# A change to a kernel

A Trainium2 kernel in Tile for eight cores. Each change is traced through the code before it is run; then its result is given, and at the end why.

## The inputs

From the reference program:

~~~python
D_MODEL = 1024
BATCH = 1
SEQ = 512
DEPTH = 1
HEAD_DIM = 64
FOX_HEADS = 8
SWA_Q_HEADS = 8
SWA_KV_HEADS = 2
SWA_GROUP = SWA_Q_HEADS // SWA_KV_HEADS
WINDOW = 128
Q_BLOCK = 128
D_FF = 2816
ROPE_THETA = 10000.0
RMS_EPS = 1e-6
FOX_WIDTH = FOX_HEADS * HEAD_DIM
SWA_Q_WIDTH = SWA_Q_HEADS * HEAD_DIM
SWA_KV_WIDTH = SWA_KV_HEADS * HEAD_DIM
IN_SPLIT_SIZES = (FOX_WIDTH, FOX_WIDTH, FOX_WIDTH, FOX_HEADS, SWA_Q_WIDTH, SWA_KV_WIDTH, SWA_KV_WIDTH, D_MODEL, D_MODEL)
IN_COLS = sum(IN_SPLIT_SIZES)
kernel_name = "hybrid_fox_swa_sink_macaron"
_drawn_inputs = setup_float32
def setup_float32(seed: int = 0) -> dict:
    key = jax.random.key(0)
    ks = jax.random.split(key, 20)
    f32 = jnp.float32
    def dense(k, fan_in, fan_out):
        return jax.random.normal(k, (DEPTH, fan_in, fan_out), f32) * fan_in ** -0.5
    def gain(k):
        return 1.0 + 0.05 * jax.random.normal(k, (DEPTH, D_MODEL), f32)
    return {
        "x": jax.random.normal(ks[0], (BATCH, SEQ, D_MODEL), f32),
        "ffn1_pre_g": gain(ks[1]),
        "ffn1_post_g": gain(ks[2]),
        "ffn1_w_gate": dense(ks[3], D_MODEL, D_FF),
        "ffn1_w_up": dense(ks[4], D_MODEL, D_FF),
        "ffn1_w_down": dense(ks[5], D_FF, D_MODEL),
        "mix_pre_g": gain(ks[6]),
        "mix_post_g": gain(ks[7]),
        "w_in": dense(ks[8], D_MODEL, IN_COLS),
        "fox_forget_bias": 1.0 + 3.0 * jax.random.uniform(ks[9], (DEPTH, FOX_HEADS), f32),
        "swa_sinks": 0.5 * jax.random.normal(ks[10], (DEPTH, SWA_Q_HEADS), f32),
        "w_branch_fox": dense(ks[11], FOX_WIDTH, D_MODEL),
        "w_branch_swa": dense(ks[12], SWA_Q_WIDTH, D_MODEL),
        "w_out": dense(ks[13], D_MODEL, D_MODEL),
        "ffn2_pre_g": gain(ks[14]),
        "ffn2_post_g": gain(ks[15]),
        "ffn2_w_gate": dense(ks[16], D_MODEL, D_FF),
        "ffn2_w_up": dense(ks[17], D_MODEL, D_FF),
        "ffn2_w_down": dense(ks[18], D_FF, D_MODEL),
    }
def setup_float32(seed=0):
    import zlib
    import numpy as np
    out = dict(_drawn_inputs(seed))
    spreads = {}
    factors = {'swa_sinks': 8.0, 'ffn2_post_g': 3.62}
    for name, (base, spread) in spreads.items():
        noise = np.random.default_rng([zlib.crc32(name.encode()), seed]).standard_normal(out[name].shape)
        drawn = base * np.exp(spread * noise) if base else spread * noise
        out[name] = __import__('jax').numpy.asarray(drawn.astype(out[name].dtype))
    for name, factor in factors.items():
        out[name] = (out[name] * factor).astype(out[name].dtype)
    return out
def setup_inputs():
    return {k: jnp.asarray(v).astype(jnp.bfloat16) for k, v in setup_float32(0).items()}
~~~

## The kernel

This version passes the check below. Parts that the changes do not touch are left out, as marked.

~~~python
import numpy as np
from concourse import bass, mybir
ACT = mybir.ActivationFunctionType
ALU = mybir.AluOpType
AX = mybir.AxisListType
BF = mybir.dt.bfloat16
F32 = mybir.dt.float32
CORES = ("core_a", "core_b", "hbm")
P = 128
D, KT = 1024, 8
NQ, T, TO = 4, 128, 16
FF, FP = 352, 384
EPS = 1e-6
def input_shard_spec():
    spec = {}
    for n in ("ffn1", "ffn2"):
        spec[n + "_w_gate"] = (None, None, CORES)
        spec[n + "_w_up"] = (None, None, CORES)
        spec[n + "_w_down"] = (None, CORES, None)
    spec["w_branch_fox"] = (None, None, CORES)
    spec["w_branch_swa"] = (None, None, CORES)
    spec["w_out"] = (None, CORES, None)
# ... lines 23 to 30 left out
class Streams:
    def __init__(self):
        self.live, self.free, self.done, self.n = [], {}, {}, 0
        self.queue, self.held = [], False
        self.slots = {"mm": [0.0] * 4, "sc": [0.0] * 2, "tr": [0.0], "st": [0.0]}
# ... lines 36 to 44 left out
    def spawn(self, gen, t=0.0):
        self.live.append([t, self.n, gen])
        self.n += 1
    def run(self):
        parked = []
        while self.live or parked or self.queue:
            self.live.sort(key=lambda s: (s[0], s[1]))
            if self.queue and not self.held:
                pe = self.free.get("PE", 0.0)
                best = min(self.queue, key=lambda e: (max(pe, e[0][0]), e[1]))
                at = max(pe, best[0][0])
                if not self.live or at <= self.live[0][0]:
                    self.queue.remove(best)
                    best[0][0] = at
                    self.live.insert(0, best[0])
                    self.held = True
            if not self.live:
                raise RuntimeError("streams wait for events nobody sets: %s" % [p[1] for p in parked])
# ... lines 63 to 69 left out
            if kind == "at":
                cur[0] = max(cur[0], what[1])
            elif kind == "spawn":
                self.spawn(what[1], cur[0])
            elif kind == "get":
# ... lines 75 to 77 left out
            elif kind == "put":
# ... lines 79 to 84 left out
                self.held = False
            elif kind == "set":
                self.done[what[1]] = cur[0]
                for p in [p for p in parked if p[1] == what[1]]:
                    parked.remove(p)
                    p[0][0] = max(p[0][0], cur[0])
                    self.live.append(p[0])
            elif kind == "wait":
                if what[1] in self.done:
                    cur[0] = max(cur[0], self.done[what[1]])
                else:
                    self.live.remove(cur)
                    parked.append((cur, what[1]))
            else:
                start = max(cur[0], self.free.get(kind, 0.0))
                self.free[kind] = start + what[1]
                cur[0] = start + what[1] + what[2]
def V(n, c=1.04):
    return ("DVE", 70 + n * c, 170.0)
def A(n):
    return ("ACT", 75 + n * 0.833, 200.0)
def G(n):
    return ("POOL", n, 100.0)
def M(n, cols=T, lat=200.0):
    return ("PE", n * max(29.0, cols / 1.95 + 2.5), lat)
def NET(kb):
    return ("NET", kb * 22.7, 650.0)
def kernel(tc, ins, outs):
    nc = tc.nc
    out = outs[0]
    rope_d = nc.inline_tensor(rope_const())
    E = mybir.EngineType
    with (
        tc.sbuf_pool(name="persist", bufs=1) as per,
        tc.sbuf_pool(name="work", bufs=4) as wk,
        tc.psum_pool(name="ps", bufs=1) as ps,
    ):
        def mm_ps(shape):
            return ps.tile(shape, F32, name="mm", tag="mm", bufs=4)
        def sc_ps(shape, dt=F32):
            return ps.tile(shape, dt, name="sc", tag="sc", bufs=2)
        def tr_ps(shape, dt=BF):
            return ps.tile(shape, dt, name="tr", tag="tr", bufs=1)
        def st_ps(shape, dt=F32):
            return ps.tile(shape, dt, name="st", tag="st", bufs=1)
        Q = range(NQ)
        snd_rs = [per.tile([P, 8, P], BF, name=f"srs{q}") for q in Q]
        rcv_rs = [[per.tile([P, 8, P], BF, name=f"rrs{l}{q}") for q in Q] for l in range(3)]
        snd_ag = [[per.tile([P, P], BF, name=f"sag{l}{q}") for q in Q] for l in range(4)]
        rcv_ag = [[per.tile([P, 8, P], BF, name=f"rag{l}{q}") for q in Q] for l in range(4)]
        snd_o = [per.tile([P, P], BF, name=f"so{q}") for q in Q]
        rcv_o = [per.tile([P, 8, P], BF, name=f"ro{q}") for q in Q]
        shared = [t[:] for l in rcv_rs + rcv_ag for t in l] + [t[:] for t in rcv_o]
        gu = [[per.tile([P, KT, FP], BF, name=f"gu{l}{j}") for j in range(2)] for l in range(2)]
        wd = [per.tile([P, 3, D], BF, name=f"wd{l}") for l in range(2)]
        wp = per.tile([P, KT, 4, P], BF, name="wp")
        wv = per.tile([P, KT, 129], BF, name="wv")
        wb = per.tile([P, 8, P], BF, name="wb")
        wo = per.tile([P, D], BF, name="wo")
# ... lines 144 to 149 stand in the diff
        eps = per.tile([P, 1], F32, name="eps")
        ident = per.tile([P, P], BF, name="ident")
        swap = per.tile([P, P], BF, name="swap")
        ones = per.tile([P, P], BF, name="ones")
        maskc = per.tile([P, P], BF, name="maskc")
        maskpc = per.tile([P, 2 * P], F32, name="maskpc")
        tri = per.tile([P, P], F32, name="tri")
        qf = per.tile([P, 512], BF, name="qf")
        kf = per.tile([P, 512], BF, name="kf")
        qs = per.tile([P, 512], BF, name="qs")
        ks = per.tile([P, 512], BF, name="ks")
        vsb = per.tile([P, 4, P], BF, name="vsb")
        C = per.tile([P, 512], F32, name="C")
        nsk = per.tile([P, 2], F32, name="nsk")
        fbf = per.tile([P, 1], F32, name="fbf")
        gsig = [per.tile([P, 2, T], F32, name=f"gsig{q}") for q in Q]
        xres = [per.tile([P, P], F32, name=f"xres{q}") for q in Q]
        def load_gu(l, eng):
            n = ("ffn1", "ffn2")[l]
            for j, w in enumerate(("_w_gate", "_w_up")):
                for kk in (0, 4):
                    eng.dma_start(
                        out=gu[l][j][:, kk : kk + 4, 0:FF],
                        in_=ins[n + w][0].rearrange("(k p) f -> p k f", p=P)[:, kk : kk + 4, :],
                    )
        def load_wd(l, eng):
# ... lines 176 to 214 stand in the diff
            )
        nc.vector.memset(ident[:], 0.0)
        tri_fill(ident[:], ALU.not_equal, 1.0)
        nc.vector.memset(eps[:], EPS)
        nc.vector.memset(ones[:], 1.0 / D)
        for j in range(2):
            nc.vector.memset(gu[0][j][:, :, FF:FP], 0.0)
        nc.vector.memset(wd[0][96:128, 2, :], 0.0)
        nc.vector.memset(maskc[:], 0.0)
        tri_fill(maskc[:], ALU.is_ge, -1e38)
        nc.vector.memset(maskpc[:], 0.0)
        tri_fill(maskpc[:, 0:P], ALU.is_gt, -1e38, sign=-1)
        tri_fill(maskpc[:, P : 2 * P], ALU.is_ge, -1e38)
        nc.vector.memset(tri[:], -1.0)
        tri_fill(tri[:], ALU.is_ge, 0.0, sign=-1)
        for j in range(2):
            nc.gpsimd.memset(gu[1][j][:, :, FF:FP], 0.0)
        nc.gpsimd.memset(wd[1][96:128, 2, :], 0.0)
        for t in (qf, kf, qs, ks):
            nc.gpsimd.memset(t[64:128, :], 0.0)
        for b in (0, 64):
            nc.gpsimd.tensor_copy(swap[:, b : b + 32], ident[:, b + 32 : b + 64])
# ... lines 237 to 243 stand in the diff
            def a2a(dst, src):
                s = next(sems)
                inc = cc.remote_dma_broadcast_einops(
                    dst[:], src[:], remote_sem=s, rearrange="R p S f -> S p R f"
                )
                cc.wait_inc(s, inc, acquire=[dst[:]])
            def allgather(dst, src):
                s = next(sems)
                inc = cc.remote_dma_broadcast_einops(dst[:], src, remote_sem=s, repeat="R p f -> S p R f")
                cc.wait_inc(s, inc, acquire=[dst[:]])
            def gain(i):
                return gT[:, 8 * i : 8 * i + 8].unsqueeze(2).broadcast_to([P, 8, TO])
            def v3(ap):
# ... lines 257 to 284 stand in the diff
                yield M(1, 48)
                nc.vector.tensor_copy(gT[:, 8:48], g[:, 8:48])
                yield V(40)
                yield ("put", "st")
                for i in (1, 5):
# ... lines 290 to 296 stand in the diff
                yield G(500)
            def agr(l, q):
                ag = rcv_ag[l][q]
# ... lines 300 to 306 stand in the diff
                            pt[:, j, :], gu[l][w][:, k, P * j : P * j + P], rhs(k), start=k == 0, stop=k == KT - 1
                        )
                        if k in (3, 7):
                            yield M(4, lat=0.0)
                return pt
            def ffn(l, q, prio, src, post, nxt):
                tag = f"{l}{q}"
                yield ("wait", f"ag{src}{q}")
                yield ("get", "mm")
                yield ("lock", (prio, q))
# ... lines 317 to 329 stand in the diff
                    yield ("get", "mm")
                    pd = mm_ps([P, 2, T])
                    for e in range(2):
                        m = 2 * i + e
                        for j in range(3):
                            nc.tensor.matmul(
                                pd[:, e, :], wd[l][:, j, m * P : (m + 1) * P], hT[:, j, :], start=j == 0, stop=j == 2
                            )
                    yield M(6, lat=0.0)
# ... lines 339 to 350 stand in the diff
                    nc.scalar.activation(s[:], i[:], f, bias=b, scale=sc)
                    yield A(3 * T)
# ... lines 353 to 359 stand in the diff
                nc.vector.tensor_tensor(hT[:], cs[0][:], pu[:], ALU.mult)
# ... lines 361 to 366 stand in the diff
                yield ("PE", 0.0, 200.0)
                if i % 2:
                    nc.vector.tensor_copy(o, a)
                    yield V(2 * T)
                else:
                    nc.scalar.activation(o, a, ACT.Copy)
                    yield A(2 * T)
                yield ("put", "mm")
                yield ("set", ev)
            def rstd(src, name):
                sq = wk.tile([P, P], BF, name="sq", bufs=4)
                nc.scalar.activation(sq[:], src, ACT.Square)
                yield A(P)
                yield ("get", "st")
                st = st_ps([P, TO])
                for m in range(8):
                    nc.tensor.matmul(st[:], ones[:], sq[:, m * TO : (m + 1) * TO], start=m == 0, stop=m == 7)
                yield M(8, 32)
                r = wk.tile([P, TO], F32, name=name, bufs=4)
                nc.scalar.activation(r[:], st[:], ACT.Ln, bias=eps[:])
                yield A(TO)
                yield ("put", "st")
                nc.scalar.activation(r[:], r[:], ACT.Exp, scale=-0.5)
                yield A(TO)
                return r
            def prenorm(l, q, pre, ev):
                xg = wk.tile([P, P], F32, name="xg")
                nc.vector.tensor_tensor(v3(xg[:]), v3(xres[q][:]), gain(pre), ALU.mult)
                yield ("DVE", 203.0, 0.0)
                r = yield from rstd(xres[q][:], "r2")
                nc.vector.tensor_tensor(v3(snd_ag[l][q][:]), v3(xg[:]), bc(r[:]), ALU.mult)
                yield V(P)
                allgather(rcv_ag[l][q], snd_ag[l][q][:])
                yield NET(32)
                yield ("set", ev)
            def exchange(l, q, rs, post, nxt):
                for i in range(4):
                    yield ("wait", f"{rs}{i}")
                r = rcv_rs[l][q]
                a2a(r, snd_rs[q])
                yield NET(32)
                a4 = wk.tile([P, 4, P], BF, name="a4", bufs=3)
                a2 = wk.tile([P, 2, P], BF, name="a2")
                hs = wk.tile([P, P], F32, name="hs")
                hg = wk.tile([P, P], F32, name="hg")
                nc.vector.tensor_tensor(a4[:], r[:, 0:4, :], r[:, 4:8, :], ALU.add)
                yield V(512, 0.52)
                nc.vector.tensor_tensor(a2[:], a4[:, 0:2, :], a4[:, 2:4, :], ALU.add)
                yield V(256, 0.52)
                nc.vector.tensor_tensor(hs[:], a2[:, 0, :], a2[:, 1, :], ALU.add)
                yield V(P)
                nc.vector.tensor_tensor(v3(hg[:]), v3(hs[:]), gain(post), ALU.mult)
                yield ("DVE", 203.0, 0.0)
                r1 = yield from rstd(hs[:], "r1")
                nc.vector.tensor_tensor(v3(hg[:]), v3(hg[:]), bc(r1[:]), ALU.mult)
                yield V(P)
                if nxt is None:
                    yield from final(q, hg)
                    return
                nc.vector.tensor_tensor(xres[q][:], xres[q][:], hg[:], ALU.add)
                yield V(P)
                yield from prenorm(nxt, q, 2 * nxt, f"ag{nxt}{q}")
            def final(q, hg):
                nc.vector.tensor_tensor(snd_ag[3][q][:], xres[q][:], hg[:], ALU.add)
                yield V(P)
                rcv = rcv_ag[3][q]
                allgather(rcv, snd_ag[3][q][:])
                yield NET(32)
                yield ("get", "tr")
                tp = tr_ps([P, D])
                rk = wk.tile([P, 8, T], BF, name="agk", bufs=2)
                nc.vector.tensor_copy(
                    rk[:].rearrange("p k (r t) -> p r k t", t=TO), rcv[:].rearrange("p r (k t) -> p r k t", t=TO)
                )
                yield ("DVE", 400.0, 200.0)
                for m in range(8):
                    nc.tensor.transpose(tp[:, m * P : (m + 1) * P], rk[:, m, :], ident[:])
                yield M(8)
                ob = wk.tile([P, D], BF, name="ot", bufs=2)
                nc.vector.tensor_copy(ob[:, 0:512], tp[:, 0:512])
                yield V(512)
                nc.vector.tensor_copy(ob[:, 512:], tp[:, 512:])
                yield V(512)
                yield ("put", "tr")
                nc.sync.dma_start(out=out[0, T * q : T * q + T, :], in_=ob[:])
            def mixer(q):
                yield ("wait", f"ag1{q}")
                ag, rhs = rcv_ag[1][q], agr(1, q)
                agk = wk.tile([P, KT, T], BF, name="agk", bufs=2)
                nc.vector.tensor_copy(
                    agk[:].rearrange("p k (r t) -> p r k t", t=TO), ag[:].rearrange("p r (k t) -> p r k t", t=TO)
                )
                yield ("DVE", 400.0, 0.0)
                def ptile(i, dst):
                    for k in range(KT):
                        nc.tensor.matmul(dst, wp[:, k, i, :], rhs(k), start=k == 0, stop=k == KT - 1)
                        if k in (3, 7):
                            yield M(4, lat=0.0)
                yield ("get", "mm", 2)
                yield ("get", "sc")
                yield ("lock", (2, q))
                p1 = mm_ps([P, T])
                yield from ptile(1, p1[:])
                yield ("spawn", rope_part(q, p1))
                p0 = mm_ps([P, T])
                yield from ptile(0, p0[:])
                yield ("spawn", qk_part(q, p0))
                pv = sc_ps([P, 129])
                for k in range(KT):
                    nc.tensor.matmul(pv[:], agk[:, k, :], wv[:, k, :], start=k == 0, stop=k == KT - 1)
                    if k in (3, 7):
                        yield M(4, 129, lat=0.0)
                yield ("spawn", v_part(q, pv))
                yield ("unlock",)
                yield ("spawn", attn(q))
                yield ("get", "mm")
                yield ("lock", (2.5, q))
                pg = mm_ps([P, 2, T])
                for i in range(2):
                    yield from ptile(2 + i, pg[:, i, :])
                yield ("unlock",)
                yield ("spawn", gate_part(q, pg))
                yield ("wait", f"ago{q}")
                yield ("get", "mm", 2)
                yield ("lock", (3, q))
                ro = rcv_o[q]
                pa, pb = mm_ps([P, T]), mm_ps([P, T])
                for r in range(8):
                    nc.tensor.matmul(pa[:], wb[0:64, r, :], ro[0:64, r, :], start=r == 0, stop=r == 7)
                    nc.tensor.matmul(pb[:], wb[64:128, r, :], ro[64:128, r, :], start=r == 0, stop=r == 7)
                yield M(9)
                yield ("unlock",)
                ma = wk.tile([P, T], F32, name="ma", bufs=2)
                mb = wk.tile([P, T], F32, name="mb", bufs=2)
                mg = wk.tile([P, T], BF, name="mg")
                nc.vector.tensor_tensor(ma[:], pa[:], gsig[q][:, 0, :], ALU.mult)
                yield ("DVE", 203.0, 0.0)
                nc.vector.tensor_tensor(mb[:], pb[:], gsig[q][:, 1, :], ALU.mult)
                yield V(T)
                yield ("put", "mm", 2)
                nc.vector.tensor_tensor(mg[:], ma[:], mb[:], ALU.add)
                yield V(T)
                yield ("lock", (3, q))
                for i in range(4):
                    yield ("get", "mm")
                    pt = mm_ps([P, 2, T])
                    for e in range(2):
                        m = 2 * i + e
                        nc.tensor.matmul(pt[:, e, :], wo[:, m * P : (m + 1) * P], mg[:], start=True, stop=True)
                    yield M(2, lat=0.0)
                    yield ("spawn", scatter(i, pt, q, f"rsm{q}{i}"))
                yield ("unlock",)
                yield ("spawn", exchange(1, q, f"rsm{q}", 3, 2))
            def qk_part(q, p0):
                cs = slice(T * q, T * q + T)
                yield ("PE", 0.0, 200.0)
                nc.scalar.activation(qf[0:64, cs], p0[0:64, :], ACT.Copy, scale=0.125)
                yield A(T)
                nc.scalar.activation(kf[0:64, cs], p0[64:128, :], ACT.Copy)
                yield A(T)
                yield ("put", "mm")
                yield ("set", f"qk{q}")
            def rope_part(q, p1):
                cs = slice(T * q, T * q + T)
                yield ("PE", 0.0, 200.0)
                qk = wk.tile([P, T], BF, name="qk")
                nc.scalar.activation(qk[:], p1[:], ACT.Copy)
                yield A(T)
                rc = wk.tile([P, T], F32, name="rc", bufs=2)
                nc.vector.tensor_tensor(rc[:], p1[:], rope[:, 0, cs], ALU.mult)
                yield V(T)
                yield ("put", "mm")
                yield ("get", "sc")
                pr = sc_ps([P, T])
                nc.tensor.matmul(pr[:], swap[:], qk[:], start=True, stop=True)
                yield M(1)
                rs = wk.tile([P, T], F32, name="rs", bufs=2)
                nc.vector.tensor_tensor(rs[:], pr[:], rope[:, 1, cs], ALU.mult)
                yield V(T)
                yield ("put", "sc")
                nc.gpsimd.tensor_tensor(rc[:], rc[:], rs[:], ALU.add)
                yield G(430)
                nc.gpsimd.tensor_scalar(qs[0:64, cs], rc[0:64, :], 0.125, None, ALU.mult)
                yield G(300)
                nc.gpsimd.tensor_copy(ks[0:64, cs], rc[64:128, :])
                yield G(300)
                yield ("set", f"rope{q}")
            def v_part(q, pv):
                cs = slice(T * q, T * q + T)
                yield ("PE", 0.0, 200.0)
                z = wk.tile([P, 1], F32, name="z")
                e = wk.tile([P, 1], F32, name="e")
                lf = wk.tile([P, 1], F32, name="lf")
                nc.scalar.activation(e[:], pv[:, 128:129], ACT.Abs, bias=fbf[:])
                yield A(2)
                nc.vector.tensor_scalar(z[:], pv[:, 128:129], fbf[:], 0.0, ALU.add, ALU.min)
                nc.scalar.activation(e[:], e[:], ACT.Exp, scale=-1.0)
                yield A(2)
                nc.scalar.activation(e[:], e[:], ACT.Ln, bias=1.0)
                yield A(2)
                nc.scalar.activation(vsb[:, q, :], pv[:, 0:128], ACT.Copy)
                yield ("ACT", 190.0, 0.0)
                yield ("put", "sc")
                lb = wk.tile([P, P], F32, name="lb", bufs=2)
                nc.vector.tensor_tensor(lf[:], z[:], e[:], ALU.subtract)
                yield V(2)
                nc.vector.tensor_copy(lb[:], lf[:].broadcast_to([P, P]))
                yield V(128)
                yield ("get", "sc")
                cps = sc_ps([P, T])
                nc.tensor.matmul(cps[:], lb[:], tri[:], start=True, stop=True)
                yield M(4)
                if q == 0:
                    nc.vector.tensor_copy(C[:, cs], cps[:])
                else:
                    nc.vector.tensor_scalar(C[:, cs], cps[:], C[:, T * q - 1 : T * q], None, ALU.add)
# ... lines 583 to 588 stand in the diff
                nc.vector.tensor_scalar(g[:], pg[:], -40.0, None, ALU.max)
                yield V(2 * T)
                yield ("put", "mm")
                for f, b, s in ((ACT.Exp, 0.0, -1.0), (ACT.Ln, 1.0, 1.0), (ACT.Exp, 0.0, -1.0)):
                    nc.scalar.activation(g[:], g[:], f, bias=b, scale=s)
                    yield A(2 * T)
            def attn(q):
                for w in (f"qk{q}", f"rope{q}", f"C{q}"):
                    yield ("wait", w)
                qc = slice(P * q, P * q + P)
                nk = P * (q + 1)
                n2 = P if q == 0 else 2 * P
                nb = n2 // P
                k0 = nk - n2
                yield ("get", "sc", 2)
                sf = sc_ps([P, 512])
                nc.tensor.matmul(sf[:, 0:nk], qf[:, qc], kf[:, 0:nk], start=True, stop=False)
                nc.tensor.matmul(sf[:, nk - P : nk], ident[:], maskc[:], start=False, stop=True)
                yield M(1, nk + P, 0.0)
                ssw = sc_ps([P, 2 * P])
                nc.tensor.matmul(ssw[:, 0:n2], qs[:, qc], ks[:, k0:nk], start=True, stop=True)
                yield M(1, n2)
                st = wk.tile([P, 8], F32, name="stt", bufs=4)
                s2 = wk.tile([P, 512], F32, name="s2", bufs=2)
                nc.vector.tensor_tensor_reduce(
                    s2[:, 0:nk], sf[:, 0:nk], C[:, 0:nk], -1.0, 3e38, ALU.add, ALU.min, st[:, 0:1]
                )
                yield V(nk)
                yield ("put", "sc")
                pf = wk.tile([P, 512], BF, name="pf", bufs=2)
                nc.scalar.activation(
                    pf[:, 0:nk], s2[:, 0:nk], ACT.Exp, scale=-1.0, bias=st[:, 0:1], accum_out=st[:, 1:2]
                )
                s3 = wk.tile([P, 2 * P], F32, name="s3", bufs=2)
                nc.vector.tensor_tensor_reduce(
                    s3[:, 0:n2], ssw[:, 0:n2], maskpc[:, 2 * P - n2 :], -1.0, nsk[:, 0:1], ALU.add, ALU.min, st[:, 2:3]
                )
                yield V(n2)
                yield ("put", "sc")
                psw = wk.tile([P, 2 * P], BF, name="psw", bufs=3)
                nc.scalar.activation(
                    psw[:, 0:n2], s3[:, 0:n2], ACT.Exp, scale=-1.0, bias=st[:, 2:3], accum_out=st[:, 3:4]
                )
                yield A(nk)
                yield A(n2)
                nc.scalar.activation(st[:, 4:5], nsk[:, 1:2], ACT.Exp, bias=st[:, 2:3])
                yield A(1)
                yield ("get", "tr")
                tp = tr_ps([P, 768])
                for b in range(q + 1):
                    nc.tensor.transpose(tp[:, b * P : b * P + P], pf[:, b * P : b * P + P], ident[:])
                for b in range(nb):
                    nc.tensor.transpose(tp[:, nk + b * P : nk + b * P + P], psw[:, b * P : b * P + P], ident[:])
                yield M(q + 1 + nb, P)
                pT = wk.tile([P, 768], BF, name="pT", bufs=2)
                nc.vector.tensor_copy(pT[:, 0 : nk + n2], tp[:, 0 : nk + n2])
                yield V(nk + n2, 0.52)
                yield ("put", "tr")
                nc.vector.tensor_scalar(st[:, 3:4], st[:, 3:4], st[:, 4:5], None, ALU.add)
                nc.vector.reciprocal(st[:, 5:6], st[:, 1:2])
                nc.vector.reciprocal(st[:, 6:7], st[:, 3:4])
                yield ("get", "sc")
                po = sc_ps([P, P])
                for b in range(q + 1):
                    nc.tensor.matmul(
                        po[:, 0:64], pT[:, b * P : b * P + P], vsb[:, b, 0:64], start=b == 0, stop=b == q
                    )
                for b in range(nb):
                    nc.tensor.matmul(
                        po[:, 64:128],
                        pT[:, nk + b * P : nk + b * P + P],
                        vsb[:, q + 1 - nb + b, 64:128],
                        start=b == 0,
                        stop=b == nb - 1,
                    )
                yield ("DVE", 300.0, 0.0)
                yield M(q + 1 + nb, 64)
                ob = wk.tile([P, P], BF, name="ob")
                nc.vector.tensor_scalar(ob[:, 0:64], po[:, 0:64], st[:, 5:6], None, ALU.mult)
                nc.vector.tensor_scalar(ob[:, 64:128], po[:, 64:128], st[:, 6:7], None, ALU.mult)
                yield V(200)
                yield ("put", "sc")
                yield ("get", "tr")
                ot = tr_ps([P, P])
                nc.tensor.transpose(ot[:], ob[:], ident[:])
                yield M(1, P)
                nc.scalar.activation(snd_o[q][:], ot[:], ACT.Copy)
                yield A(P)
                yield ("put", "tr")
# ... lines 678 to 683 stand in the diff
                S.spawn(mixer(q))
                S.spawn(ffn(1, q, 4, 2, 5, None))
            S.spawn(gains_late())
            S.run()
~~~

## The check

Each version is built for the chip and then run in the instruction-level simulator with its race detector on. The run must end, and the outputs must be finite and agree with the reference within bounds. A version can fail by a data race, a semaphore race, a deadlock, NaN or inf, wrong values, a read of memory that it has not written, or a refusal by the build. The simulator fills memory that was never written with NaN and refuses most reads of bytes that still belong to an earlier tile. Tile gives a tile its slot at its first write; tiles of one tag take their slots in the order in which the code first writes them, while other ready work may be reordered; a deadlock over slots is found when the kernel is built. The race detector takes semaphore waits and drains, with what follows from them, as order. Queue order serves between TensorE's matmuls and transposes, except in the row-tile case below; on another engine it does not order a compute instruction's write after an earlier compute instruction's read, whatever the distance. It also counts as data races, when nothing orders them, two engines on one PSUM bank and 32-partition quadrant, reads included; two matmuls from different row tiles of one tiling mode into one bank and quadrant; and two Pool instructions in which different Q7 cores both read or both write the same 16 partitions, the cores being counted from each operand's start partition. A wait on an engine's compute instruction covers its earlier compute instructions. Most reads of SBUF or PSUM bytes last written under another tensor's name are refused, padding included.

## Change 1, to the kernel above

~~~diff
--- before.py
+++ after.py
@@ -144,6 +144,9 @@
         rope = per.tile([P, 2, 512], F32, name="rope")
         gsm = per.tile([48, P], BF, name="gsm")
         gT = per.tile([P, 48], F32, name="gT")
+        x0 = per.tile([P, D], BF, name="x0")
+        xg0 = per.tile([P, KT, T], BF, name="xg0")
+        R0 = per.tile([P, T], F32, name="R0")
         xo = [per.tile([32, D], BF, name=f"xo{i}") for i in range(2)]
         fb = per.tile([P, 1], BF, name="fb")
         sk = per.tile([P, 1], BF, name="sk")
@@ -176,39 +179,68 @@
             w = ins[("ffn1", "ffn2")[l] + "_w_down"][0]
             eng.dma_start(out=wd[l][:, 0:2, :], in_=w[0:256, :].rearrange("(k p) f -> p k f", p=P))
             eng.dma_start(out=wd[l][0:96, 2, :], in_=w[256:352, :])
+        own = (1, 2, 3, 0)
+        nc.sync.dma_start(out=x0[:], in_=ins["x"][0, 0:T, :])
+        gains = ("ffn1_pre_g", "ffn1_post_g", "mix_pre_g", "mix_post_g", "ffn2_pre_g", "ffn2_post_g")
+        def load_gain(i, eng):
+            eng.dma_start(out=gsm[8 * i : 8 * i + 8, :], in_=ins[gains[i]][0].rearrange("(k p) -> k p", p=P))
+        load_gain(0, nc.scalar)
         apid = nc.scalar.partition_id()
-        for q in Q:
+        for i, q in enumerate(own):
             nc.scalar.dma_start(
-                out=xo[q // 2][TO * (q % 2) : TO * (q % 2) + TO, :], in_=ins["x"][0, bass.ds(apid * TO + T * q, TO), :]
-            )
-        gains = ("ffn1_pre_g", "ffn1_post_g", "mix_pre_g", "mix_post_g", "ffn2_pre_g", "ffn2_post_g")
-        for i, g in enumerate(gains):
-            (nc.sync if i < 1 else nc.gpsimd).dma_start(
-                out=gsm[8 * i : 8 * i + 8, :], in_=ins[g][0].rearrange("(k p) -> k p", p=P)
+                out=xo[i // 2][TO * (i % 2) : TO * (i % 2) + TO, :], in_=ins["x"][0, bass.ds(apid * TO + T * q, TO), :]
             )
         nc.scalar.preload_act_table_set("natural_log_exp_and_others")
         load_gu(0, nc.sync)
         load_wd(0, nc.sync)
+        for i in range(1, 6):
+            load_gain(i, nc.sync)
         pid = nc.sync.partition_id()
         win = ins["w_in"][0].rearrange("(k p) c -> p k c", p=P)
         grp = pid // 4
-        nc.sync.dma_start(out=wp[:, :, 1, 0:64], in_=win[:, :, bass.ds(pid * 64 + 1544, 64)])
-        nc.sync.dma_start(out=wp[:, :, 1, 64:128], in_=win[:, :, bass.ds(grp * 64 + 2056, 64)])
-        nc.sync.dma_start(out=wp[:, :, 0, 0:64], in_=win[:, :, bass.ds(pid * 64, 64)])
-        nc.sync.dma_start(out=wp[:, :, 0, 64:128], in_=win[:, :, bass.ds(pid * 64 + 512, 64)])
-        nc.sync.dma_start(out=wv[:, :, 0:64], in_=win[:, :, bass.ds(pid * 64 + 1024, 64)])
-        nc.sync.dma_start(out=wv[:, :, 64:128], in_=win[:, :, bass.ds(grp * 64 + 2184, 64)])
-        nc.sync.dma_start(out=wv[:, :, 128:129], in_=win[:, :, bass.ds(pid + 1536, 1)])
-        nc.sync.dma_start(out=fb[:], in_=ins["fox_forget_bias"][0:1, bass.ds(pid, 1)].broadcast_to([P, 1]))
-        nc.sync.dma_start(out=sk[:], in_=ins["swa_sinks"][0:1, bass.ds(pid, 1)].broadcast_to([P, 1]))
-        nc.sync.dma_start(out=rope[:], in_=rope_d[:])
-        nc.sync.dma_start(out=wp[:, :, 2, :], in_=win[:, :, bass.ds(pid * 128 + 2312, 128)])
-        nc.sync.dma_start(out=wp[:, :, 3, :], in_=win[:, :, bass.ds(pid * 128 + 3336, 128)])
-        nc.sync.dma_start(out=wb[0:64, :, :], in_=ins["w_branch_fox"][0].rearrange("(r p) c -> p r c", p=64))
-        nc.sync.dma_start(out=wb[64:128, :, :], in_=ins["w_branch_swa"][0].rearrange("(r p) c -> p r c", p=64))
-        nc.sync.dma_start(out=wo[:], in_=ins["w_out"][0])
-        load_gu(1, nc.sync)
-        load_wd(1, nc.sync)
+        def win_load(dst, start, n):
+            return lambda: nc.sync.dma_start(out=dst, in_=win[:, :, bass.ds(start, n)])
+        def gu_load(l, j, kk):
+            w = ins[("ffn1", "ffn2")[l] + ("_w_gate", "_w_up")[j]][0].rearrange("(k p) f -> p k f", p=P)
+            return lambda: nc.sync.dma_start(out=gu[l][j][:, kk : kk + 4, 0:FF], in_=w[:, kk : kk + 4, :])
+        def wb_load(b, name):
+            return lambda: nc.sync.dma_start(
+                out=wb[b : b + 64, :, :], in_=ins[name][0].rearrange("(r p) c -> p r c", p=64)
+            )
+        def one_load(dst, src):
+            return lambda: nc.sync.dma_start(out=dst, in_=src)
+        groups = {
+            "hT00": (
+                wp[0:1, 0, 1, 0:1],
+                win_load(wp[:, :, 1, 0:64], pid * 64 + 1544, 64),
+                win_load(wp[:, :, 1, 64:128], grp * 64 + 2056, 64),
+                one_load(rope[:], rope_d[:]),
+            ),
+            "hT01": (
+                wp[0:1, 0, 0, 0:1],
+                win_load(wp[:, :, 0, 0:64], pid * 64, 64),
+                win_load(wp[:, :, 0, 64:128], pid * 64 + 512, 64),
+                win_load(wv[:, :, 0:64], pid * 64 + 1024, 64),
+                win_load(wv[:, :, 64:128], grp * 64 + 2184, 64),
+                win_load(wv[:, :, 128:129], pid + 1536, 1),
+                one_load(fb[:], ins["fox_forget_bias"][0:1, bass.ds(pid, 1)].broadcast_to([P, 1])),
+                one_load(sk[:], ins["swa_sinks"][0:1, bass.ds(pid, 1)].broadcast_to([P, 1])),
+            ),
+            "hT02": (
+                wp[0:1, 0, 2, 0:1],
+                win_load(wp[:, :, 2, :], pid * 128 + 2312, 128),
+                win_load(wp[:, :, 3, :], pid * 128 + 3336, 128),
+            ),
+            "hT03": (
+                wb[0:1, 0, 0:1],
+                wb_load(0, "w_branch_fox"),
+                wb_load(64, "w_branch_swa"),
+                one_load(wo[:], ins["w_out"][0]),
+            ),
+            "C0": (gu[1][0][0:1, 0, 0:1], gu_load(1, 0, 0), gu_load(1, 0, 4)),
+            "C1": (gu[1][1][0:1, 0, 0:1], gu_load(1, 1, 0), gu_load(1, 1, 4)),
+            "C2": (wd[1][0:1, 0, 0:1], lambda: load_wd(1, nc.sync)),
+        }
         def tri_fill(t, keep_op, fill, base=0, sign=1):
             nc.gpsimd.affine_select(
                 out=t, in_=t, pattern=[[-sign, P]], compare_op=keep_op, fill=fill, base=base, channel_multiplier=sign
@@ -237,7 +269,7 @@
             nc.gpsimd.tensor_copy(swap[:, b + 32 : b + 64], ident[:, b : b + 32])
         with (
             tc.collective(replica_groups=[list(range(8))], shared_outs=shared, sems=32) as cc,
-            tc.manual_schedule(engines={E.PE, E.DVE, E.Activation, E.Pool}),
+            tc.manual_schedule(engines={E.PE, E.DVE, E.Activation, E.Pool, E.SP}),
         ):
             sems = iter(cc.sems)
             S = Streams()
@@ -257,28 +289,62 @@
                 return ap.rearrange("p (m t) -> p m t", t=TO)
             def bc(r):
                 return r.unsqueeze(1).broadcast_to([P, 8, TO])
-            def start():
+            def let_go(ev, src):
+                dst, *loads = groups[ev]
+                nc.gpsimd.tensor_copy(dst, src)
+                for load in loads:
+                    load()
+            def start0():
                 yield ("at", 2700.0)
                 yield ("get", "st")
                 yield ("get", "tr")
                 g = st_ps([P, 8], BF)
                 nc.tensor.transpose(g[:], gsm[0:8, :], ident[0:8, 0:8])
-                yield M(1, 8)
                 nc.vector.tensor_copy(gT[:, 0:8], g[:])
-                yield V(8)
+                tp = tr_ps([P, KT, T])
+                for k in range(KT):
+                    nc.tensor.transpose(tp[:, k, :], x0[:, k * P : (k + 1) * P], ident[:])
+                    if k % 4 == 3:
+                        yield M(4, 220)
+                        h = slice(k - 3, k + 1)
+                        gb = gT[:, h].unsqueeze(2).broadcast_to([P, 4, T])
+                        nc.vector.tensor_tensor(xg0[:, h, :], tp[:, h, :], gb, ALU.mult)
+                        yield ("DVE", 600.0, 0.0)
                 yield ("put", "st")
+                yield ("set", "ag00")
+                sq = wk.tile([P, KT, T], BF, name="agk", bufs=2)
+                yield ("at", 5300.0)
+                for k in (0, 4):
+                    nc.scalar.activation(sq[:, k : k + 4, :], tp[:, k : k + 4, :], ACT.Square)
+                    yield A(512)
+                yield ("put", "tr")
+                yield ("get", "st")
+                st = st_ps([P, T])
+                for k in range(KT):
+                    nc.tensor.matmul(st[:], ones[:], sq[:, k, :], start=k == 0, stop=k == 7)
+                yield M(8)
+                nc.scalar.activation(R0[:], st[:], ACT.Ln, bias=eps[:])
+                yield A(T)
+                yield ("put", "st")
+                nc.scalar.activation(R0[:], R0[:], ACT.Exp, scale=-0.5)
+                yield A(T)
+            def start():
+                yield ("at", 5000.0)
+                yield ("get", "tr")
                 for i in range(2):
                     tp = tr_ps([P, KT, 32])
                     for k in range(KT):
                         nc.tensor.transpose(tp[:, k, :], xo[i][:, k * P : (k + 1) * P], ident[0:32, 0:32])
                     yield M(8, 64)
-                    for q in (2 * i, 2 * i + 1):
-                        nc.vector.tensor_copy(v3(xres[q][:]), tp[:, :, TO * (q % 2) : TO * (q % 2) + TO])
+                    for j in range(2):
+                        q = own[2 * i + j]
+                        nc.vector.tensor_copy(v3(xres[q][:]), tp[:, :, TO * j : TO * j + TO])
                         yield V(P)
-                        yield ("spawn", prenorm(0, q, 0, f"ag0{q}"))
+                        if q:
+                            yield ("spawn", prenorm(0, q, 0, f"ag0{q}"))
                 yield ("put", "tr")
             def gains_late():
-                yield ("at", 13000.0)
+                yield ("at", 11500.0)
                 yield ("get", "st")
                 g = st_ps([P, 48], BF)
                 nc.tensor.transpose(g[:], gsm[:], ident[0:48, 0:48])
@@ -290,7 +356,7 @@
                     c = gT[:, 8 * i : 8 * i + 8]
                     nc.vector.tensor_scalar(c, c, 0.5, None, ALU.mult)
                     yield V(8)
-                yield ("at", 16000.0)
+                yield ("wait", "hT02")
                 nc.gpsimd.tensor_scalar(nsk[:, 0:1], sk[:], -1.0, None, ALU.mult)
                 nc.gpsimd.tensor_copy(nsk[:, 1:2], sk[:])
                 nc.gpsimd.tensor_copy(fbf[:], fb[:])
@@ -300,7 +366,7 @@
                 return lambda k: ag[:, :, k * TO : (k + 1) * TO]
             def tiles3(l, w, q, src):
                 pt = mm_ps([P, 3, T])
-                rhs = agr(src, q)
+                rhs = agr(src, q) if (l, q) != (0, 0) else lambda k: xg0[:, k, :]
                 for j in range(3):
                     for k in range(KT):
                         nc.tensor.matmul(
@@ -317,13 +383,13 @@
                 pg = yield from tiles3(l, 0, q, src)
                 yield ("unlock",)
                 cs = []
-                yield ("spawn", silu_part(pg, cs))
+                yield ("spawn", silu_part(pg, cs, (l, q) == (0, 0)))
                 yield ("get", "mm")
                 yield ("lock", (prio, q))
                 pu = yield from tiles3(l, 1, q, src)
                 yield ("unlock",)
                 hT = wk.tile([P, 3, T], BF, name="hT", bufs=3)
-                yield ("spawn", up_part(pu, cs, hT, "hT" + tag))
+                yield ("spawn", up_part(pu, cs, hT, "hT" + tag, (l, q) == (0, 0)))
                 yield ("wait", "hT" + tag)
                 yield ("lock", (prio, q))
                 for i in range(4):
@@ -339,12 +405,16 @@
                     yield ("spawn", scatter(i, pd, q, f"rs{l}{q}{i}"))
                 yield ("unlock",)
                 yield ("spawn", exchange(2 * l, q, f"rs{l}{q}", post, nxt))
-            def silu_part(pg, cs):
+            R0b = R0[:].unsqueeze(1).broadcast_to([P, 3, T])
+            def silu_part(pg, cs, scale):
                 c = wk.tile([P, 3, T], F32, name="c", bufs=3)
                 s = wk.tile([P, 3, T], F32, name="s", bufs=3)
                 cs += [c, s]
                 yield ("PE", 0.0, 200.0)
-                nc.vector.tensor_scalar(c[:], pg[:], -40.0, None, ALU.max)
+                if scale:
+                    nc.vector.tensor_tensor(c[:], pg[:], R0b, ALU.mult)
+                    yield V(3 * T)
+                nc.vector.tensor_scalar(c[:], c[:] if scale else pg[:], -40.0, None, ALU.max)
                 yield V(3 * T)
                 yield ("put", "mm")
                 for i, f, b, sc in ((c, ACT.Exp, 0.0, -1.0), (s, ACT.Ln, 1.0, 1.0), (s, ACT.Exp, 0.0, -1.0)):
@@ -353,7 +423,13 @@
                 nc.gpsimd.tensor_tensor(c[:], c[:], s[:], ALU.mult)
                 yield G(1100)
                 cs.append(1)
-            def up_part(pu, cs, hT, ev):
+            def up_part(pu, cs, hT, ev, scale):
+                if scale:
+                    us = wk.tile([P, 3, T], F32, name="us", bufs=1)
+                    yield ("PE", 0.0, 200.0)
+                    nc.vector.tensor_tensor(us[:], pu[:], R0b, ALU.mult)
+                    yield V(3 * T)
+                    pu = us
                 while len(cs) < 3:
                     yield ("PE", 0.0, 100.0)
                 yield ("PE", 0.0, 200.0)
@@ -361,6 +437,8 @@
                 yield V(3 * T)
                 yield ("put", "mm")
                 yield ("set", ev)
+                if ev in groups:
+                    let_go(ev, hT[0:1, 0, 0:1])
             def scatter(i, pt, q, ev):
                 o = snd_rs[q][:, :, 2 * TO * i : 2 * TO * (i + 1)].rearrange("p s (m t) -> p s m t", t=TO)
                 a = pt[:].rearrange("p m (s t) -> p s m t", t=TO)
@@ -583,6 +661,8 @@
                 yield V(T)
                 yield ("put", "sc")
                 yield ("set", f"C{q}")
+                if f"C{q}" in groups:
+                    let_go(f"C{q}", C[0:1, T * q : T * q + 1])
             def gate_part(q, pg):
                 g = gsig[q]
                 yield ("PE", 0.0, 200.0)
@@ -678,6 +758,7 @@
                 allgather(rcv_o[q], snd_o[q][:])
                 yield NET(32)
                 yield ("set", f"ago{q}")
+            S.spawn(start0())
             S.spawn(start())
             for q in Q:
                 S.spawn(ffn(0, q, 1, 0, 1, 1))
~~~

### Trace

1. The diff in order.
   - New SBUF tiles `x0`, `xg0`, `R0`.
   - Loads reordered. `xo` is filled in `own` order (1, 2, 3, 0). Later weights move into `groups`.
   - E.SP joins the manual schedule.
   - `let_go` and `start0` are new. `start` moves to 5000 and skips the prenorm of q=0. `gains_late` moves to 11500 and waits for `hT02`.
   - `tiles3` reads `xg0` for (0,0). `silu_part` and `up_part` multiply by `R0b`. `us` is new.
   - `let_go` is called after the `hT*` and `C*` events. `start0` is spawned first.

2. New tiles: `x0` 2048, `xg0` 2048, `R0` 512 and `us` 1536 bytes per partition, 6 KiB in all. The full total cannot be formed from the printed lines. PSUM stays at 4+2+1+1 = 8 banks: `tp` [P,8,128] BF is 2048 bytes, and `st` [P,128] F32 is 512.

3. Operands of `start0`. The transposes write BF from BF `x0`. `gT[:, 0:8]` comes from `gsm[0:8, :]`, which `load_gain(0, nc.scalar)` loads. Each VectorE multiply has one PSUM input (`tp`) and one SBUF input. The ScalarE squares read `tp` and write SBUF. All are legal by the Trainium skill's PSUM page (at most one PSUM tensor input for VectorE).

4. Do the columns agree? `agr` orders tokens as r*16+t. The `xo` load puts token `apid*TO + T*q + t` on core `apid`, so q=0 covers tokens 0..127 in order, as `x0[0:T]` does. For `own`, slot (i//2, i%2) matches `q = own[2*i + j]` in `start`: (0,0)→1, (0,1)→2, (1,0)→3, (1,1)→0. `xres[0]` is still written. These agree.

5. `let_go`: `nc.gpsimd.tensor_copy(dst, src)` writes one element of the weight tile, and the DMA over that element then depends on it. The sources `hT[0:1,0,0:1]` and `C[0:1,...]` are SBUF and already written. For `sk` and `fb`, the group at `hT01` precedes `hT02`, which `gains_late` awaits. The loads are traced before their readers in the mixer and in ffn 1, which come later. Closed.

6. Slots. `start0` holds st and tr, puts st, later puts tr, then gets st again. It never holds tr while asking for st a second time. `start` asks only for tr. There is no cycle here.

7. Suspicion: `R0` is written by `start0` and read by `silu_part` through `R0b`. No `wait` event names it; only `ag00` starts `ffn(0,0)`, and `yield ("set", "ag00")` stands before the squares. Under the manual schedule, the order in which the generators emit is the traced order, and dependencies follow it. So is the read emitted after both writes? The model clock decides, and it can be run by hand.

8. `start0` starts at 2700. `M(4, 220)` costs 4*(112.8+2.5) = 461.3, plus 200 latency, giving 3361.3. DVE 600 gives 3961.3. The second half reaches 4622.6, and its DVE step 5222.6. `ag00` is set at 5222.6.

9. `ffn(0,0)` takes a free mm slot and the lock at 5222.6. Each `M(4, lat=0.0)` costs 4*68.14 = 272.6. Six of them end at 5495.1, 5767.7, 6040.3, 6312.8, 6585.4 and 6857.9. At 6857.9 it unlocks and spawns `silu_part` with that time.

10. `start0` meanwhile resumes at 5300. `A(512)` costs 501.5 plus 200: 6001.5, then 6703. It puts tr, gets st, emits eight matmuls and yields `M(8)` = 545.1. PE is free at 6857.9 because the sixth chunk was booked at 6585.4. So the matmuls run 6857.9 to 7403.0 and `start0` resumes at 7603.0. It then emits `nc.scalar.activation(R0[:], st[:], ACT.Ln, bias=eps[:])`. `A(T)` is 181.6+200, so the Exp that turns this logarithm into the rstd is emitted at 7984.6.

11. `silu_part` at 6857.9 yields `("PE", 0.0, 200.0)`, whose start is max(6857.9, free PE).
    - Without another booking, free PE is 7403.0, so it resumes at 7603.0. On that tie `start0` has the lower number n and emits Ln first.
    - `start`, released when tr is put at 6703, may book `M(8, 64)` = 282.6 before 6857.9. PE is then free at 7685.6, and `silu_part` resumes at 7885.6. `start0` still emits Exp at 7984.6.
    - If `start` books before `start0`, the st matmuls end at 7685.6. Both streams resume at 7885.6, with Ln emitted first and Exp at 8267.2.

    The get and put branches are left out, but every one of these orders puts the read after Ln and before Exp.

12. On resuming, `silu_part` emits `nc.vector.tensor_tensor(c[:], pg[:], R0b, ALU.mult)`. The traced order on `R0` is Ln write, DVE read, Exp write. The read therefore waits for Ln, and Exp waits for the read. The accesses are ordered, so there is no race, and the bytes were written, so they are not NaN. What is read is ln(mean x² + eps), not its exponential of −0.5 times that.

13. Could the lock push the read past 7984.6? `silu_part` takes no lock, and the ffn's second `tiles3` is queued. The queue admits it only when `at <= self.live[0][0]`, which fails while `silu_part` still sits at 6857.9. So its chunks book PE only after `silu_part` has yielded its PE step.

14. Size of the error. x is standard normal over 1024 entries, so mean x² is about 1±0.04 and its logarithm about ±0.04, where the rstd is about 1. The gate `c` for tokens 0..127 collapses to a few hundredths of its value, sometimes with flipped sign. silu of it is then nearly c/2, almost linear. The post norm in `exchange` rescales the sum to unit size, but the direction is wrong. That enters `xres[0]`, the mixer and ffn 2, and keys from these tokens reach later queries too.

15. `up_part`: its read is emitted after the second `tiles3`, which needs six more chunks (1635 ns) from about 7400 at the earliest, so near 9000. That is after Exp, so `us` is right. The fault lies in the gate alone.

16. Weighing: the gate reads `R0` between Ln and Exp by the schedule's own arithmetic. Dependency tracking makes that order certain, so no race detector sees it. All values stay finite. The other places examined close. The forecast is finite but wrong outputs, strongest in the first 128 tokens. The main reserve is the left-out lines of `Streams`.

Verdict before the run: it gives wrong values (chance of passing: 14 in 100).

### Result

The version was refused by the build.

~~~text
ValueError: Not enough space for pool "work" with 54.25 kb per partition, max_allocated=0 in MemoryType.SB. There was 52.21875 kb per partition left
Pool allocated at kernel.py:119
~~~

## Trying a fix

The message gives pool "work" a need of 54.25 kb and 52.21875 kb left after "persist": 55,552 against 53,472 bytes, so 2,080 are missing. The printed tags of "work" sum to exactly 55,552, `us` taking 1,536. The change adds 4,608 persistent bytes (`x0`, `xg0`, `R0`) plus `us`, 6,144 against a former spare of 4,064.

A repair must free 2,080 bytes. `xg0` fits an `agk` slot exactly and is dead before the mixer needs a third one; that gives 2,048, still 32 short. `us` fits an `s2` slot, which only `attn` uses later, and gives 1,536.

Steps 10 to 12 name a second fault behind this one: the gate reads `R0` between Ln and Exp. An event set after Exp, awaited by both readers, supplies the missing order.

~~~diff
--- before.py
+++ after.py
@@ -146,5 +146,4 @@
         gT = per.tile([P, 48], F32, name="gT")
         x0 = per.tile([P, D], BF, name="x0")
-        xg0 = per.tile([P, KT, T], BF, name="xg0")
         R0 = per.tile([P, T], F32, name="R0")
         xo = [per.tile([32, D], BF, name=f"xo{i}") for i in range(2)]
@@ -329,4 +328,5 @@
                 nc.scalar.activation(R0[:], R0[:], ACT.Exp, scale=-0.5)
                 yield A(T)
+                yield ("set", "R0")
             def start():
                 yield ("at", 5000.0)
@@ -407,4 +407,5 @@
                 yield ("spawn", exchange(2 * l, q, f"rs{l}{q}", post, nxt))
             R0b = R0[:].unsqueeze(1).broadcast_to([P, 3, T])
+            xg0 = wk.tile([P, KT, T], BF, name="agk", bufs=2)
             def silu_part(pg, cs, scale):
                 c = wk.tile([P, 3, T], F32, name="c", bufs=3)
@@ -413,4 +414,5 @@
                 yield ("PE", 0.0, 200.0)
                 if scale:
+                    yield ("wait", "R0")
                     nc.vector.tensor_tensor(c[:], pg[:], R0b, ALU.mult)
                     yield V(3 * T)
@@ -426,6 +428,7 @@
             def up_part(pu, cs, hT, ev, scale):
                 if scale:
-                    us = wk.tile([P, 3, T], F32, name="us", bufs=1)
+                    us = wk.tile([P, 3, T], F32, name="s2", bufs=2)
                     yield ("PE", 0.0, 200.0)
+                    yield ("wait", "R0")
                     nc.vector.tensor_tensor(us[:], pu[:], R0b, ALU.mult)
                     yield V(3 * T)
~~~

"work" falls to 54,016 bytes and 55,520 are left, so 1,504 stay spare. The last reads of `xg0` and `us` are emitted before a third `agk` or `s2` tile is written, so no slot cycle arises. The streams waiting for `R0` hold mm slots but no lock, and `start0` needs only st. The risk is in parts never built so far: the loads under the SP manual schedule, and the unused `rcv_ag[0][0]`. Chance of passing: 77 in 100.

The patched version passed the check.

The run confirms that "work" now fits and that the whole patched version passes the simulator's check; it was not run on a chip. The move of `xg0`, the move of `us` and the event `R0` were not tested alone. The patch cures the overflow and keeps the change. The wait in `up_part` may be more order than needed, by step 15. `silu_part` now holds its mm slot until `R0` is set.

## Why change 1 failed

The rule comes from the message: the tiles of `work`, each tag counted `bufs` times, must fit in what `persist` leaves. Spare room alone protected these lines before the change.

The second fault has its own rule. Under the manual schedule a read sees the writes emitted before it, so whatever releases the reader must come after the last write that the read needs has been emitted. Here `ag00` starts `ffn(0,0)` before `R0` is written at all, and only the model clock placed the read.

The trace in hindsight. Step 2 went wrong: "The full total cannot be formed from the printed lines." The tile declarations of `persist` and of `work` are printed. With each buffer rounded up to 32 bytes, `persist` sums to 155.625 KiB; with 54.25 for `work` that is 209.875, above the roughly 208 KiB per partition that the Trainium skill's SBUF page calls usable. The 6 KiB of growth was counted correctly, but treated as harmless without comparing it with the spare. Step 16's "The other places examined close" inherits this.

The `R0` fault of steps 7 to 14 rests on arithmetic that recounts correctly, though the get and put branches are left out. Whether it gives wrong values was not run: the patched version, the first with this change to be built, already sets `R0` after the Exp and waits for it. As a forecast of the first failure it misses, because no program was built.

To carry over. When a change adds persistent SBUF tiles or a new work tag, multiply every tag by its `bufs`, add both pools, and compare the total with the roughly 208 KiB usable per partition before tracing any schedule. A growth of 6 KiB can decide the case.
